# A change to a kernel

A Trainium2 kernel in Tile. Each change is traced through the code before it is run; then its result is given, and at the end why.

## The inputs

From the reference program:

~~~python
D_MODEL = 1024
BATCH = 1
SEQ = 2048
DEPTH = 1
GLA_HEADS = 4
GLA_VAL_WIDTH = D_MODEL // 2
GLA_DV = GLA_VAL_WIDTH // GLA_HEADS
GLA_DK = GLA_DV // 2
GLA_KEY_WIDTH = GLA_HEADS * GLA_DK
GLA_GATE_RANK = 16
GLA_TAU = 16.0
GLA_CHUNK = 64
ATT_WIDTH = D_MODEL - GLA_VAL_WIDTH
ATT_HEAD_DIM = 64
ATT_HEADS = ATT_WIDTH // ATT_HEAD_DIM
ROT_DIM = ATT_HEAD_DIM // 4
ROPE_THETA = 500000.0
DILATED_PATTERNS = ((128, 1), (512, 4), (2048, 16))
MIX_WIDTH = GLA_VAL_WIDTH + ATT_WIDTH
IN_WIDTH = 2 * GLA_KEY_WIDTH + 2 * GLA_VAL_WIDTH + 2 * GLA_GATE_RANK + 3 * ATT_WIDTH
MOE_GROUPS = 4
MOE_EXPERTS_PER_GROUP = 8
MOE_N_EXPERTS = MOE_GROUPS * MOE_EXPERTS_PER_GROUP
MOE_TOP_K = 2
MOE_D_FF = D_MODEL // 2
MOE_BLOCK = 128
EPS = 1e-6
NEG_INF = -1e30
kernel_name = 'hybrid_gla_dilated_attn_hier_moe'
_drawn_inputs = setup_inputs
def setup_inputs(seed: int = 0) -> dict:
    key = jax.random.key(seed)
    ks = jax.random.split(key, 18)
    def nrm(k, shape, scale):
        return jax.random.normal(k, shape, jnp.float32) * scale
    return {
        'x': nrm(ks[0], (BATCH, SEQ, D_MODEL), 1.0),
        'norm1_w': 1.0 + nrm(ks[1], (DEPTH, D_MODEL), 0.02),
        'w_in': nrm(ks[2], (DEPTH, D_MODEL, IN_WIDTH), D_MODEL ** -0.5),
        'gla_fwd_gate_w': nrm(ks[3], (DEPTH, GLA_GATE_RANK, GLA_KEY_WIDTH), GLA_GATE_RANK ** -0.5),
        'gla_fwd_gate_b': nrm(ks[4], (DEPTH, GLA_KEY_WIDTH), 0.1),
        'gla_bwd_gate_w': nrm(ks[5], (DEPTH, GLA_GATE_RANK, GLA_KEY_WIDTH), GLA_GATE_RANK ** -0.5),
        'gla_bwd_gate_b': nrm(ks[6], (DEPTH, GLA_KEY_WIDTH), 0.1),
        'gla_norm_w': 1.0 + nrm(ks[7], (DEPTH, GLA_DV), 0.02),
        'w_out': nrm(ks[8], (DEPTH, MIX_WIDTH, D_MODEL), MIX_WIDTH ** -0.5),
        'norm2_w': 1.0 + nrm(ks[9], (DEPTH, D_MODEL), 0.02),
        'router_group_w': nrm(ks[10], (DEPTH, D_MODEL, MOE_GROUPS), D_MODEL ** -0.5),
        'router_group_b': nrm(ks[11], (DEPTH, MOE_GROUPS), 0.01),
        'router_expert_w': nrm(ks[12], (DEPTH, MOE_GROUPS, D_MODEL, MOE_EXPERTS_PER_GROUP), D_MODEL ** -0.5),
        'router_expert_b': nrm(ks[13], (DEPTH, MOE_GROUPS, MOE_EXPERTS_PER_GROUP), 0.01),
        'expert_w_gate': nrm(ks[14], (DEPTH, MOE_N_EXPERTS, D_MODEL, MOE_D_FF), D_MODEL ** -0.5),
        'expert_w_up': nrm(ks[15], (DEPTH, MOE_N_EXPERTS, D_MODEL, MOE_D_FF), D_MODEL ** -0.5),
        'expert_w_down': nrm(ks[16], (DEPTH, MOE_N_EXPERTS, MOE_D_FF, D_MODEL), MOE_D_FF ** -0.5),
        'final_norm_w': 1.0 + nrm(ks[17], (D_MODEL,), 0.02),
    }
def setup_inputs(seed=0):
    import zlib
    import numpy as np
    out = dict(_drawn_inputs(seed))
    spreads = {}
    factors = {'router_group_b': 4.781, 'router_expert_b': 3.526, 'final_norm_w': 2.877}
    for name, (base, spread) in spreads.items():
        noise = np.random.default_rng([zlib.crc32(name.encode()), seed]).standard_normal(out[name].shape)
        drawn = base * np.exp(spread * noise) if base else spread * noise
        out[name] = __import__('jax').numpy.asarray(drawn.astype(out[name].dtype))
    for name, factor in factors.items():
        out[name] = (out[name] * factor).astype(out[name].dtype)
    return out
~~~

## The kernel

This version passes the check below. Parts that the changes do not touch are left out, as marked.

~~~python
import math
from contextlib import ExitStack
from itertools import zip_longest
import numpy as np
import concourse.bass as bass
import concourse.tile as tile
from concourse import mybir
from concourse.bass import ds
from concourse.masks import make_identity
from concourse._compat import with_exitstack
F32 = mybir.dt.float32
F32R = mybir.dt.float32r
# ... lines 13 to 16 left out
I8 = mybir.dt.int8
# ... lines 18 to 20 left out
PSUM = bass.MemoryType.PSUM
DRAM = bass.MemoryType.DRAM
P = 128
S = 2048
D = 1024
KD = D // P
NQ = 4
TQ = S // NQ
# ... lines 29 to 31 left out
NWIDE = 16
CAPX = 32
NGRP = NWIDE * CAPX // P
ROWS = P + CAPX
# ... lines 36 to 42 stand in the diff
    return ap.bitcast(F32)
def host_constants():
    t = np.arange(S, dtype=np.float32)
    inv = np.float32(500000.0) ** (-(np.arange(0, 16, 2, dtype=np.float32) / np.float32(16)))
    ang = t[:, None] * inv.astype(np.float32)[None, :]
    cos, sin = np.cos(ang).T.astype(np.float32), np.sin(ang).T.astype(np.float32)
    one, zero = np.ones((48, S), np.float32), np.zeros((48, S), np.float32)
# ... lines 50 to 53 left out
    amask = np.concatenate([band(np.arange(128), np.arange(256) - 64), band(np.arange(128), np.arange(128))], 1)
    return {"ropec": np.ascontiguousarray(ropec), "ropes": np.ascontiguousarray(ropes), "amask": amask}
@with_exitstack
def tile_trunk(ctx, tc, x, norm1_w, w_in, gfw, gfb, gbw, gbb, gnw, w_out, norm2_w, rgw, rgb, rew, reb,
               ewg, ewu, ewd, fnw, ropec, ropes, amask, out, upto=99, dump=None):
    nc = tc.nc
    V, A, G, T, SY = nc.vector, nc.scalar, nc.gpsimd, nc.tensor, nc.sync
    dr = ctx.enter_context(tc.tile_pool(name="dr", bufs=1, space=DRAM))
    scr = {}
    def scratch(name, shape, dt=F32):
        scr[name] = dr.tile(list(shape), dt, name="s_" + name)
        return scr[name]
    uS = [scratch("uhi", (NQ - 2, P, KD * TQ)), scratch("ulo", (NQ - 2, P, KD * TQ))]
    qS = scratch("q", (8, 130, S))
    khS, klS = scratch("khi", (8, 64, S)), scratch("klo", (8, 66, S))
    vS = scratch("v", (S, 512))
    gvS = scratch("gv", (S, 512))
# ... lines 71 to 77 stand in the diff
    hS = scratch("h", (S, D))
    uS2 = scratch("u2", (S, D))
    xS = scratch("xlist", (2, NE))
    cp = ctx.enter_context(tc.tile_pool(name="cp", bufs=1, reuse_waits="tile"))
    ident = cp.tile([P, P], F32, name="ident")
# ... lines 83 to 92 stand in the diff
    def twice(t):
        return bass.AP(tensor=t.tensor, offset=t.offset, ap=[[0, 2]] + list(t.ap))
    def finish():
# ... lines 96 to 98 left out
    def split(dst_hi, dst_lo, src):
        A.copy(dst_hi, src)
        V.tensor_tensor(dst_lo, src, f32(dst_hi), op=ALU.subtract)
    def w_stat(pm, u, w, m0, m):
        ps = pm.tile([P, 512], F32, name="psm")
        (uh, ul), (wh, wl) = u, w
        for k in range(KD):
            T.matmul(ps[:m], wh[:, k, m0:m0 + m], uh[:, k, :], start=(k == 0), stop=False)
# ... lines 107 to 128 stand in the diff
        return (lambda t: t[:, c::st][:, 128 * j:128 * j + 128]), (lambda t: t[:, c::st][:, k0:k1]), \
            am[:, k0 + off:k1 + off], k1 - k0
    def joint_lse(half, pS, lp):
        hs = slice(4 * half, 4 * half + 4)
        V_l = lp.tile([P, 3, 64], F32, name="lz")
        mine = lambda t: t.rearrange("p (a c) -> p a c", a=3)[:, :, 64 * half:64 * half + 64]
        A.activation(V_l, mine(zt), AF.Ln)
        V.tensor_tensor(V_l, V_l, mine(nm), op=ALU.subtract)
        ps = pS.tile([P, 512], F32, name="psS")
        for p in range(3):
            T.transpose(ps[0:64, p * P:p * P + P], V_l[:, p], ident)
        lt = lp.tile([64, 3, P], F32, name="lt")
        V.tensor_copy(lt, ps[0:64, 0:3 * P].rearrange("q (a t) -> q a t", a=3))
        for p in range(3):
# ... lines 143 to 149 stand in the diff
                SY.dma_start(R2[16 * h:16 * h + 16, p - 1, :].rearrange("s (c l) -> s c l", c=c),
                             lseS[p, 4 * half + h].rearrange("(c s l) -> s c l", c=c, s=16))
        yield
        for p, c in ((1, 4), (2, 16)):
            V.tensor_copy(R[:, p, :].rearrange("p (l c) -> p l c", c=c),
                          R2[:, p - 1, :].rearrange("p (c l) -> p l c", c=c))
        M = lp.tile([64, P], F32, name="M")
        V.tensor_tensor(M, R[:, 0], R[:, 1], op=ALU.max)
        V.tensor_tensor(M, M, R[:, 2], op=ALU.max)
        V.tensor_tensor(R, R, M[:, None, :].to_broadcast([64, 3, P]), op=ALU.subtract)
        A.activation(R, R, AF.Exp)
        Z = lp.tile([64, P], F32, name="Z")
        V.tensor_tensor(Z, R[:, 0], R[:, 1], op=ALU.add)
        V.tensor_tensor(Z, Z, R[:, 2], op=ALU.add)
        yield
        A.activation(Z, Z, AF.Ln)
        V.tensor_tensor(Z, Z, M, op=ALU.add)
        V.tensor_scalar(Z, Z, -8.0, None, op0=ALU.mult)
        Lh = lp.tile([64, P], F32R, name="Lh")
        Ll = lp.tile([64, P], F32R, name="Ll")
        split(Lh, Ll, Z)
        for i, t in ((0, Lh), (1, Ll)):
            SY.dma_start(qS[hs, 128 + i].rearrange("h (s t) -> h s t", s=16), f32(t))
# ... lines 173 to 186 stand in the diff
            ev = c1.enter_context(tc.tile_pool(name="ev", bufs=2, reuse_waits="tile"))
            xp = c1.enter_context(tc.tile_pool(name="xp", bufs=2, reuse_waits="tile"))
# ... lines 189 to 194 stand in the diff
                SY.dma_start(XT[q, i], xr[q * TQ + i * P:q * TQ + (i + 1) * P, :])
            def norm_tile(q, i):
                if i == 0:
                    U[q] = [up[q % 2].tile([P, KD, TQ], F32R, name=n) for n in ("uhi", "ulo")]
                xt = XT.pop((q, i))
                xs = xp.tile([P, D], F32, name="xs")
                ss = sm.tile([P, 1], F32, name="ss")
# ... lines 202 to 218 left out
            def att_pair(q, u, w, m, name, j, cs, sn):
                dh, dl = (qS[:, 64:128], qS[:, 0:64]) if name == "q" else (khS, klS[:, 0:64])
                ps = w_stat(pm, u, w, 128 * m, 128)
                hi = ev.tile([P, TQ], F32R, name="ehi")
                lo = ev.tile([P, TQ], F32R, name="elo")
# ... lines 224 to 232 left out
            def rope_load(q):
                ct = [ev.tile([P, 512], F32, name=n) for n in ("cs", "sn")]
                for t, src in zip(ct, (ropec, ropes)):
                    SY.dma_start(t, src[:, q * TQ:(q + 1) * TQ])
                return ct
            A.dma_start(n1b, row_bcast(norm1_w, D))
# ... lines 239 to 244 stand in the diff
                turn_tile(0, i, xs)
# ... lines 246 to 252 stand in the diff
                for n in range(8):
                    if len(wq) < 4 and n % 2 == 0:
                        wq.append(load_w(wa, (C_AQ, C_AQ, C_AK, C_AK)[n // 2 + 1] + 256 * ((n // 2 + 1) % 2), 256))
                    if q == 0:
                        G.dma_start(klS[:, 64:66, 256 * n:256 * n + 256], one)
                    if q + 1 < NQ:
                        if n % 2 == 0:
                            x_load(q + 1, n // 2)
                            xs = norm_tile(q + 1, n // 2)
# ... lines 262 to 274 stand in the diff
                G.dma_start(ulo.rearrange("p k t -> p (k t)"), uS[1][q])
                return uhi, ulo
            def feat_group(q, u, w, m0, m, dst, r0):
                ps = w_stat(pm, u, w, m0, m)
# ... lines 279 to 312 stand in the diff
                            maxima_load(h + 1)
                        ps = pS.tile([P, 512], F32, name="psS")
# ... lines 315 to 331 stand in the diff
            def all_maxima():
# ... lines 333 to 366 stand in the diff
    cw_ = ctx.enter_context(ExitStack())
    pb = [cw_.enter_context(tc.tile_pool(name=n, bufs=1, reuse_waits="tile")) for n in ("pb0", "pb1")]
# ... lines 369 to 380 stand in the diff
            for t, src in ((ak, twice(khS[h])), (aq, qS[h, 0:128]), (bk, klS[h]), (bq, qS[h, 64:130])):
                G.dma_start(t, src)
            return aq, ak, bq, bk
        def val_load(h, p):
            vt = vp.tile([P, 16, 64], F32, name="vt")
            cols = slice(64 * h, 64 * h + 64)
            if p == 0:
                SY.dma_start(vt, vS[:, cols].rearrange("(b p) n -> p b n", p=P))
            elif p == 1:
                for c in range(4):
                    SY.dma_start(vt[:, 4 * c:4 * c + 4], vS[:, cols].rearrange("(j p c) n -> c p j n", p=P, c=4)[c])
            else:
                SY.dma_start(vt, vS[:, cols].rearrange("(p c) n -> p c n", c=16))
            return vt
        def wout_load(k):
# ... lines 396 to 402 stand in the diff
            for h in range(8):
                for n, b in enumerate((7, 0, 1, 2, 3, 4, 5, 6)):
                    yield h, 0, [(0, b), (0, b + 8)], {5: [0], 7: [1]}.get(n, [])
# ... lines 406 to 410 left out
        def att_scores(h, p, blocks):
            if h not in ATT:
                ATT[h] = att_load(h)
            aq, ak, bq, bk = ATT[h]
            st = (1, 4, 16)[p]
            nj = S // st // P
            ps = psS.tile([P, 512], F32, name="psS")
# ... lines 418 to 431 left out
            for es in ([slice(0, len(blocks))] if same else [slice(i, i + 1) for i in range(len(blocks))]):
                lo, n, o = win[es.start]
                ne, n1 = es.stop - es.start, min(n, lo + 64) if p < 2 else 64
                A.activation(pv[:, es, 0:n], sv[:, es, o:o + n], AF.Exp, scale=0.125)
                G.affine_select(out=pv[:, es, 0:n1], in_=pv[:, es, 0:n1], pattern=[[0, ne], [1, n1]],
                                compare_op=ALU.is_ge, fill=0.0, base=64 - lo, channel_multiplier=-1)
                if n > n1:
                    G.affine_select(out=pv[:, es, n1:n], in_=pv[:, es, n1:n], pattern=[[0, ne], [-1, n - n1]],
                                    compare_op=ALU.is_ge, fill=0.0, base=64 + lo - n1, channel_multiplier=1)
            return pt
        def att_values(h, p, blocks, full, pt):
# ... lines 443 to 447 left out
            st = (1, 4, 16)[p]
# ... lines 449 to 462 left out
            for v_, pc, m, e, oc, n in order_:
                if m not in OUTS:
                    OUTS[m] = [psO.tile([P, 512], F32, name="pso"), [True, True]]
                po, first = OUTS[m]
                T.matmul(po[64 * e:64 * e + 64, oc:oc + n], v_, pt[:, pc:pc + n], start=first[e], stop=True,
                         skip_group_check=True)
                first[e] = False
            for m in full:
                po, _ = OUTS.pop(m)
# ... lines 472 to 480 left out
        def attention():
# ... lines 482 to 484 left out
            for t in range(len(steps) + LAG):
                if t < len(steps):
                    h, p, blocks, full = steps[t]
# ... lines 488 to 499 left out
                yield
                if t >= LAG:
                    att_values(*pend.pop(0))
            SY.dma_start(attS[384:512], ACC[3])
# ... lines 504 to 646 stand in the diff
            def gate_load(i4):
                sg = gs.tile([P, 4, P], F32, name="sg")
                SY.dma_start(sg, ggS[512 * i4:512 * i4 + 512, cols].rearrange("(i p) n -> p i n", p=P))
# ... lines 650 to 660 left out
                    V.scalar_tensor_tensor(oe[:, i], oe[:, i], vr[:, i:i + 1], sg[:, i], op0=ALU.mult, op1=ALU.mult)
            as_ = scores(0)
            yield
# ... lines 664 to 677 stand in the diff
            A.dma_start(*done)
        def both(a, b):
            live = [a, b]
            while live:
                for x in list(live):
                    try:
                        next(x)
# ... lines 685 to 697 stand in the diff
        for n, _ in enumerate(attention()):
            if n % 8 == 7:
# ... lines 700 to 709 stand in the diff
    iota32 = dp.tile([P, NE], F32, name="iota32")
    G.iota(iota32, pattern=[[1, NE]], base=0, channel_multiplier=0, allow_small_or_imprecise_dtypes=True)
    iotar = dp.tile([P, ROWS], F32, name="iotar")
    G.iota(iotar, pattern=[[1, ROWS]], base=0, channel_multiplier=0, allow_small_or_imprecise_dtypes=True)
    tok1 = dp.tile([P, 16], F32, name="tok1")
    G.iota(tok1, pattern=[[P, 16]], base=1, channel_multiplier=1, allow_small_or_imprecise_dtypes=True)
# ... lines 716 to 728 left out
    with ExitStack() as cc:
        wo = cc.enter_context(tc.tile_pool(name="wo", bufs=1, reuse_waits="tile"))
        mp = cc.enter_context(tc.tile_pool(name="mp", bufs=2, reuse_waits="tile"))
        rs_ = cc.enter_context(tc.tile_pool(name="rs", bufs=2, reuse_waits="tile"))
        pco = cc.enter_context(tc.tile_pool(name="pco", bufs=4, space=PSUM, reuse_waits="tile"))
        pct = cc.enter_context(tc.tile_pool(name="pct", bufs=2, space=PSUM, reuse_waits="tile"))
        pcr = cc.enter_context(tc.tile_pool(name="pcr", bufs=2, space=PSUM, reuse_waits="tile"))
        n2b = wo.tile([P, D], F32, name="n2b")
        SY.dma_start(n2b, row_bcast(norm2_w, D))
        wr = wo.tile([P, KD, 36], F32, name="wr")
# ... lines 739 to 746 left out
        G.affine_select(out=upper, in_=upper, pattern=[[1, P]], compare_op=ALU.is_gt, fill=0.0, base=0,
                        channel_multiplier=-1)
# ... lines 749 to 755 left out
        G.iota(eint, pattern=[[0, 1]], base=0, channel_multiplier=1)
        V.tensor_scalar(eint, eint, 31, None, op0=ALU.bitwise_and)
# ... lines 758 to 767 left out
        def mix_load(i):
            t0 = i * P
            at = mp.tile([P, 4, P], F32, name="at")
# ... lines 771 to 783 left out
        def mix_out(i):
            t0 = i * P
            xt, mh, ml = C.pop(i)
            po = [pco.tile([P, 512], F32, name="po") for _ in range(2)]
# ... lines 788 to 816 left out
        def route(i):
# ... lines 818 to 851 left out
            for kk in range(2):
                a_ = 2 * i + kk
# ... lines 854 to 903 left out
        for e, ps in ((0, pi), (1, pw)):
# ... lines 905 to 929 left out
    with ExitStack() as ce:
        wk = ce.enter_context(tc.tile_pool(name="wk", bufs=5, reuse_waits="tile"))
        xq = ce.enter_context(tc.tile_pool(name="xq", bufs=2, reuse_waits="tile"))
        hq = ce.enter_context(tc.tile_pool(name="hq", bufs=2, reuse_waits="tile"))
        pg = ce.enter_context(tc.tile_pool(name="pg", bufs=3, space=PSUM, reuse_waits="tile"))
        po_ = ce.enter_context(tc.tile_pool(name="po_", bufs=1, space=PSUM, reuse_waits="tile"))
        py = ce.enter_context(tc.tile_pool(name="py", bufs=2, space=PSUM, reuse_waits="tile"))
        ptp = ce.enter_context(tc.tile_pool(name="ptp", bufs=2, space=PSUM, reuse_waits="tile"))
        XT, XW, XG, UP, HM, DN, CH = {}, {}, {}, {}, {}, {}, {}
# ... lines 939 to 966 left out
            raw = wk.tile([P, 4, 512], F32, name="wraw", bufs=4)
# ... lines 968 to 982 left out
                UP[r].append(po_.tile([P, 512], F32, name="po") if r < NWIDE else None)
# ... lines 984 to 1033 left out
                    yp.append(po_.tile([P, 512], F32, name="po"))
# ... lines 1035 to 1115 left out
            V.tensor_reduce(t["ps"], big, axis=AX.X, op=ALU.add)
            V.scalar_tensor_tensor(t["ps"], iota32, 128.0, t["ps"], op0=ALU.mult, op1=ALU.add)
            G.dma_start(xS[0:1], t["ex"][0:1])
            G.dma_start(xS[1:2], t["ps"][0:1])
        for _ in range(AHEAD):
# ... lines 1121 to 1148 left out
    with ExitStack() as cx:
        xq = cx.enter_context(tc.tile_pool(name="xx", bufs=1, reuse_waits="tile"))
        px = cx.enter_context(tc.tile_pool(name="px", bufs=2, space=PSUM, reuse_waits="tile"))
# ... lines 1152 to 1215 left out
    with ExitStack() as cf:
        fp = cf.enter_context(tc.tile_pool(name="fp", bufs=6, reuse_waits="tile"))
# ... lines 1218 to 1234 left out
def kernel(**inputs):
# ... lines 1236 to 1240 left out
    for name, a in given:
        a = np.ascontiguousarray(a)
        arrays[f"in_{name}_dram"] = a
        args.append(nc.dram_tensor(f"in_{name}_dram", a.shape, mybir.dt.from_np(a.dtype), kind="ExternalInput").ap())
    args.append(nc.dram_tensor("out_0_dram", (1, S, D), F32, kind="ExternalOutput").ap())
# ... lines 1246 to 1249 left out
~~~

## The check

Each version is built for the chip and then run in the instruction-level simulator with its race detector on. The run must end, and the outputs must be finite and agree with the reference within bounds. A version can fail by a data race, a semaphore race, a deadlock, NaN or inf, wrong values, a read of memory that it has not written, or a refusal by the build. The simulator fills memory that was never written with NaN and refuses most reads of bytes that still belong to an earlier tile. Tile gives a tile its slot at its first write; tiles of one tag take their slots in the order in which the code first writes them, while other ready work may be reordered; a deadlock over slots is found when the kernel is built.

## Change 1, to the kernel above

~~~diff
--- before.py
+++ after.py
@@ -36,7 +36,12 @@
 NOROW = 1 << 20
 GLA_RATE = 0.85
 GLA_FIRST = 16
-ATT_LAG = 3
+ATT_LAG = 4
+GLA_PRIO = 0
+WRB = 3
+WOG = 0
+PPB = 5
+PSS, PSO, PSG = 4, 2, 2
 C_GQ, C_GK, C_GV, C_GG, C_LR = 0, 256, 512, 1024, 1536
 C_AQ, C_AK, C_AV = 1568, 2080, 2592
 def f32(ap):
@@ -71,7 +76,7 @@
     ggS = scratch("gg", (S, 512))
     gqS = scratch("gq", (256, S))
     gkS = scratch("gk", (256, S))
-    lrS = scratch("lr", (32, S))
+    lrS = scratch("lr", (96, S))
     lseS = scratch("lse", (3, 8, S))
     attS = scratch("att", (512, S))
     glaS = scratch("gla", (S, 512))
@@ -83,10 +88,7 @@
     make_identity(nc, ident)
     mhalf = cp.tile([P, 16], F32, name="mhalf")
     V.memset(mhalf, -0.5)
-    am = cp.tile([P, 384], F32, name="am")
     xr = x[0]
-    one = cp.tile([16, S // 8], F32, name="one")
-    V.memset(one, 1.0)
     def row_bcast(w, n):
         return bass.AP(tensor=w.tensor, offset=w.offset, ap=[[0, P], [1, n]])
     winr = w_in[0].rearrange("(k p) n -> p k n", p=P)
@@ -107,22 +109,22 @@
             T.matmul(ps[:m], wh[:, k, m0:m0 + m], ul[:, k, :], start=False, stop=False)
             T.matmul(ps[:m], wl[:, k, m0:m0 + m], uh[:, k, :], start=False, stop=(k == KD - 1))
         return ps
-    def x_stat(pm, u, w, i):
+    def x_stat(pm, u, w, i, n):
         ps = pm.tile([P, 512], F32, name="psm")
         (uh, ul), (wh, wl) = u, w
         sl = slice(i * P, (i + 1) * P)
         for k in range(KD):
-            T.matmul(ps[:, :256], uh[:, k, sl], wh[:, k, :], start=(k == 0), stop=False)
-            T.matmul(ps[:, :256], uh[:, k, sl], wl[:, k, :], start=False, stop=False)
-            T.matmul(ps[:, :256], ul[:, k, sl], wh[:, k, :], start=False, stop=(k == KD - 1))
+            T.matmul(ps[:, :n], uh[:, k, sl], wh[:, k, :n], start=(k == 0), stop=False)
+            T.matmul(ps[:, :n], uh[:, k, sl], wl[:, k, :n], start=False, stop=False)
+            T.matmul(ps[:, :n], ul[:, k, sl], wh[:, k, :n], start=False, stop=(k == KD - 1))
         return ps
     nm = cp.tile([P, 384], F32, name="nm")
     zt = cp.tile([P, 384], F32, name="zt")
     def duo(t, c):
         return t.rearrange("p (l c) -> p c l", c=16)[:, c - c % 2:c - c % 2 + 2, :]
-    def windows(p, b):
+    def windows(am, p, b):
         if p == 2:
-            return (lambda t: t[:, b::16]), (lambda t: duo(t, b)), am[:, 256:384], 128
+            return (lambda t: t[:, b::16]), None, am[:, 256:384], 128
         st, c, j, nj = (1, 0, b, 16) if p == 0 else (4, *divmod(b, 4), 4)
         k0, k1 = max(0, 128 * j - 64), min(128 * nj, 128 * j + 192)
         off = 64 - 128 * j
@@ -143,7 +145,7 @@
             SY.dma_start(lseS[p, hs].rearrange("h (b t) -> (h b) t", b=16), lt[:, p])
         yield
         R = lp.tile([64, 3, P], F32, name="R")
-        R2 = lp.tile([64, 2, P], F32, name="R2")
+        R2 = lp.tile([64, 3, P], F32, name="lt")
         SY.dma_start(R[:, 0, :], lseS[0, hs].rearrange("h (s t) -> (h s) t", s=16))
         for h in range(4):
             for p, c in ((1, 4), (2, 16)):
@@ -173,14 +175,16 @@
         yield
     with ExitStack() as ca:
         up = [ca.enter_context(tc.tile_pool(name=n, bufs=1, reuse_waits="tile")) for n in ("up0", "up1")]
-        wr = ca.enter_context(tc.tile_pool(name="wr", bufs=2, reuse_waits="tile"))
+        wr = ca.enter_context(tc.tile_pool(name="wr", bufs=WRB, reuse_waits="tile"))
         pm = ca.enter_context(tc.tile_pool(name="pm", bufs=4, space=PSUM, reuse_waits="tile"))
+        pool_w = {}
         def load_w(pool, c0, n):
-            raw = wr.tile([P, KD, 256], F32, name="wraw")
-            wh = pool.tile([P, KD, 256], F32R, name="wh")
-            wl = pool.tile([P, KD, 256], F32R, name="wl")
-            SY.dma_start(raw[:, :, :n], winr[:, :, c0:c0 + n])
-            split(wh[:, :, :n], wl[:, :, :n], raw[:, :, :n])
+            wh = pool.tile([P, KD, pool_w[pool]], F32R, name="wh")[:, :, :n]
+            wl = pool.tile([P, KD, pool_w[pool]], F32R, name="wl")[:, :, :n]
+            for k in range(0, KD, 2):
+                raw = wr.tile([P, 2, 288], F32, name="wraw")[:, :, :n]
+                SY.dma_start(raw, winr[:, k:k + 2, c0:c0 + n])
+                split(wh[:, k:k + 2], wl[:, k:k + 2], raw)
             return wh, wl
         with ExitStack() as c1:
             wa = c1.enter_context(tc.tile_pool(name="wa", bufs=4, reuse_waits="tile"))
@@ -189,6 +193,8 @@
             sm = c1.enter_context(tc.tile_pool(name="sm", bufs=4, reuse_waits="tile"))
             pt = c1.enter_context(tc.tile_pool(name="pt", bufs=2, space=PSUM, reuse_waits="tile"))
             n1b = sm.tile([P, D], F32, name="n1b", bufs=1)
+            one = sm.tile([16, S // 8], F32, name="one", bufs=1)
+            V.memset(one, 1.0)
             U, XT = {}, {}
             def x_load(q, i):
                 XT[q, i] = xp.tile([P, D], F32, name="xt", bufs=4)
@@ -239,6 +245,7 @@
             for i in range(4):
                 x_load(0, i)
             wq = []
+            pool_w[wa] = 256
             xs = norm_tile(0, 0)
             for i in range(4):
                 nxt = norm_tile(0, i + 1) if i < 3 else None
@@ -246,7 +253,6 @@
                 xs = nxt
                 if i == 1:
                     wq.append(load_w(wa, C_AQ, 256))
-            SY.dma_start(am, amask)
             for q in range(NQ):
                 cs, sn = rope_load(q)
                 xs = None
@@ -262,13 +268,65 @@
                         else:
                             turn_tile(q + 1, n // 2, xs)
                     att_pair(q, U[q], wq[n // 2], n % 2, "qk"[n // 4], n % 4, cs, sn)
+        cg = ctx.enter_context(ExitStack())
+        gr = cg.enter_context(tc.tile_pool(name="gr", bufs=1, side="right", reuse_waits="tile"))
+        w2 = gr.tile([96, 4, P], F32R, name="w2")
+        gb = gr.tile([P, 4], F32, name="gb")
+        rm = gr.tile([P, 512], BF16, name="rm")
+        GD = {}
+        def decay_constants():
+            raw = gr.tile([P, 2 * S], F32, name="tab")[0:96, 0:512].rearrange("r (g d) -> r g d", g=4)
+            V.memset(raw, 0.0)
+            for i in range(0, 96, 32):
+                SY.dma_start(raw[i:i + 16, :, 0:64], gfw[0].rearrange("r (g d) -> r g d", g=4))
+                SY.dma_start(raw[i + 16:i + 32, :, 64:128], gbw[0].rearrange("r (g d) -> r g d", g=4))
+            A.copy(w2, raw)
+            V.tensor_tensor(w2[32:64], raw[32:64], f32(w2[32:64]), op=ALU.subtract)
+            SY.dma_start(gb[0:64], gfb[0].rearrange("(g d) -> d g", g=4))
+            SY.dma_start(gb[64:128], gbb[0].rearrange("(g d) -> d g", g=4))
+            V.memset(rm, 1.0)
+            V.memset(rm[0:64, ::64], 0.0)
+            V.memset(rm[64:128, 63::64], 0.0)
+        def quarters():
+            return [slice(512 * c, 512 * c + 512) for c in range(4)]
+        def gla_decay(g, pS):
+            tab = gr.tile([P, 2 * S], F32, name="tab")
+            ta, tb = tab[:, 0:S], tab[:, S:2 * S]
+            for sl in quarters():
+                lr = gr.tile([96, 512], F32R, name="lr", bufs=2)
+                G.dma_start(lr, lrS[:, sl])
+                ps = pS.tile([P, 512], F32, name="psg")
+                T.matmul(ps, w2[:, g, :], lr, start=True, stop=True)
+                A.activation(ta[:, sl], ps, AF.Abs, bias=gb[:, g:g + 1])
+                V.tensor_scalar(tb[:, sl], ps, gb[:, g:g + 1], 0.0, op0=ALU.add, op1=ALU.min)
+                yield
+            for f, kw in ((AF.Exp, {"scale": -1.0}), (AF.Ln, {"bias": 1.0})):
+                for hf in range(2):
+                    A.activation(ta[:, 1024 * hf:1024 * hf + 1024], ta[:, 1024 * hf:1024 * hf + 1024], f, **kw)
+                    if f == AF.Exp:
+                        yield
+            dec = gr.tile([P, 32], F32, name="dec", bufs=2)
+            e3 = tb.rearrange("p (n t) -> p n t", t=64)
+            blocks = lambda t: t.rearrange("p (n t) -> p n t", t=64)
+            for sl in quarters():
+                G.tensor_tensor(tb[:, sl], tb[:, sl], ta[:, sl], op=ALU.subtract)
+                yield
+                for r, o in ((slice(0, 64), slice(None)), (slice(64, 128), slice(None, None, -1))):
+                    V.tensor_tensor_scan(ta[r, sl][:, o], rm[r, o], tb[r, sl][:, o], 0.0,
+                                         op0=ALU.mult, op1=ALU.add)
+                A.activation(tb[:, sl], ta[:, sl], AF.Exp, scale=1.0 / 16)
+                A.activation(ta[:, sl], ta[:, sl], AF.Exp, scale=-1.0 / 16)
+                yield
+            V.tensor_copy(dec[0:64], e3[0:64, :, 63])
+            V.tensor_copy(dec[64:128], e3[64:128, :, 0])
+            GD[g] = tab, dec
         with ExitStack() as c2:
             wp = c2.enter_context(tc.tile_pool(name="wp", bufs=2, reuse_waits="tile"))
             ev = c2.enter_context(tc.tile_pool(name="ev2", bufs=2, reuse_waits="tile"))
             lp = c2.enter_context(tc.tile_pool(name="lp", bufs=1, reuse_waits="tile"))
-            nw2 = ev.tile([P, 256], F32, name="nw2", bufs=1)
-            for i in range(2):
-                SY.dma_start(nw2[:, P * i:P * i + P], row_bcast(gnw, P))
+            nw2 = ev.tile([P, P], F32, name="nw2", bufs=1)
+            SY.dma_start(nw2, row_bcast(gnw, P))
+            pool_w[wp] = 288
             def load_quarter(q):
                 uhi, ulo = [up[1 - q].tile([P, KD, TQ], F32R, name=n) for n in ("uhi", "ulo")]
                 G.dma_start(uhi.rearrange("p k t -> p (k t)"), uS[0][q])
@@ -279,34 +337,54 @@
                 e = ev.tile([P, 512], F32, name="ef")
                 A.copy(e[:m], ps[:m])
                 G.dma_start(dst[r0:r0 + m, q * TQ:(q + 1) * TQ], e[:m])
-            def tok_group(q, u, w, dst, d0):
+            def low_rank(q, lt):
+                ps = pg1.tile([P, 512], F32, name="psg")
+                for i in range(4):
+                    T.transpose(ps[0:32, P * i:P * i + P], lt[:, i], ident)
+                hi, lo = [ev.tile([P, 512], F32, name="ef")[0:32] for _ in range(2)]
+                A.copy(hi.bitcast(F32R), ps[0:32])
+                V.tensor_tensor(lo, ps[0:32], hi, op=ALU.subtract)
+                for i, t in enumerate((hi, hi, lo)):
+                    G.dma_start(lrS[32 * i:32 * i + 32, q * TQ:(q + 1) * TQ], t)
+            def tok_group(q, u, w, dst, d0, n):
                 e = ev.tile([P, 4, 256], F32, name="et")
+                if n > 256:
+                    lt = ev.tile([P, 4, 32], F32, name="el", bufs=1)
                 for i in range(4):
-                    ps = x_stat(pm, u, w, i)
+                    ps = x_stat(pm, u, w, i, n)
+                    if n > 256:
+                        V.tensor_copy(lt[:, i], ps[:, 256:n])
                     if dst is ggS:
                         A.activation(e[:, i, :], ps[:, :256], AF.Silu)
                     else:
                         A.copy(e[:, i, :], ps[:, :256])
                         pump(2 if i < 2 else 1)
                 if dst is ggS:
-                    G.tensor_tensor(e, e, nw2[:, None, :].to_broadcast([P, 4, 256]), op=ALU.mult)
+                    eb = e.rearrange("p i (g n) -> p (i g) n", n=P)
+                    G.tensor_tensor(eb, eb, nw2[:, None, :].to_broadcast([P, 8, P]), op=ALU.mult)
                     pump(6)
+                if n > 256:
+                    low_rank(q, lt)
                 t0 = q * TQ
                 G.dma_start(dst[t0:t0 + TQ, d0:d0 + 256].rearrange("(i p) n -> p i n", p=P), e)
             pa = c2.enter_context(tc.tile_pool(name="pa", bufs=2, reuse_waits="tile"))
             sp = c2.enter_context(tc.tile_pool(name="sp", bufs=4, reuse_waits="tile"))
+            am = sp.tile([P, 384], F32, name="am", bufs=1)
+            SY.dma_start(am, amask)
             pS = c2.enter_context(tc.tile_pool(name="pS", bufs=3, space=PSUM, reuse_waits="tile"))
             MX = {}
+            KK = [pa.tile([P, 2, S], F32R, name=f"kk{i}", bufs=1) for i in range(2)]
+            for t in KK:
+                V.memset(f32(t)[0:64, 1], 0.0)
             def maxima_load(h):
                 aq = pa.tile([P, S], F32R, name="aq")
-                ak = pa.tile([P, S], F32R, name="ak")
-                bk = pa.tile([P, S], F32R, name="bk")
+                kk = KK[h % 2]
                 G.dma_start(aq, qS[h, 0:128])
-                G.dma_start(ak, twice(khS[h]))
-                G.dma_start(bk[64:128], klS[h, 0:64])
-                MX[h] = aq, ak, bk
+                G.dma_start(kk[:, 0], twice(khS[h]))
+                G.dma_start(kk[64:128, 1], klS[h, 0:64])
+                MX[h] = aq, kk
             def maxima(h):
-                aq, ak, bk = MX.pop(h)
+                aq, kk = MX.pop(h)
                 for p in range(3):
                     for b0 in range(0, 16, 2):
                         if p == 0 and b0 == 4 and h < 7:
@@ -315,17 +393,23 @@
                         blocks = []
                         for i in range(2):
                             b = b0 + i
-                            (qa, ka, ma, n) = windows(p, b)
+                            (qa, ka, ma, n) = windows(am, p, b)
                             o = ps[:, i * 256:i * 256 + (256 if p == 2 else n)]
-                            T.matmul(o, qa(aq), ka(ak), start=True, stop=False)
-                            T.matmul(o, qa(aq[64:128]), ka(bk[64:128]), start=False, stop=True)
-                            blocks.append((b, o[:, i * P:i * P + P] if p == 2 else o, ma, n))
+                            if p == 2:
+                                T.matmul(o, qa(aq), kk[:, :, b::16], start=True, stop=True)
+                            else:
+                                T.matmul(o, qa(aq), ka(kk[:, 0]), start=True, stop=False)
+                                T.matmul(o, qa(aq[64:128]), ka(kk[64:128, 1]), start=False, stop=True)
+                            blocks.append((b, o, ma, n))
                         for b, o, ma, n in blocks:
                             st = sp.tile([P, 256], F32, name="st")
                             col = p * 128 + h * 16 + b
+                            if p == 2:
+                                V.tensor_tensor(st[:, :n], o[:, 0:n], ma, op=ALU.add)
+                                o, ma = o[:, n:2 * n], st[:, :n]
                             V.tensor_tensor_reduce(st[:, :n], o, ma, scale=-0.125, scalar=3e38, op0=ALU.add, op1=ALU.min,
                                                    accum_out=nm[:, col:col + 1])
-                            je = sp.tile([P, 256], F32, name="je", bufs=2)
+                            je = sp.tile([P, 256], BF16, name="je", bufs=2)
                             A.activation(je[:, :n], st[:, :n], AF.Exp, bias=nm[:, col:col + 1], scale=-1.0,
                                          accum_out=zt[:, col:col + 1])
                         yield
@@ -333,34 +417,40 @@
                 for h in range(8):
                     yield from maxima(h)
             work1 = all_maxima()
+            decay_constants()
+            pg1 = c2.enter_context(tc.tile_pool(name="pg1", bufs=1, space=PSUM, reuse_waits="tile"))
+            decay0 = gla_decay(0, pg1)
             def pump(n):
                 for _ in range(n):
                     next(work1, None)
             jobs = []
             for q in (2, 3, 1, 0):
-                jobs += [(q, C_LR, 32, lrS, 0), (q, C_GQ, 256, gqS, None), (q, C_GK, 256, gkS, None)]
-                jobs += [(q, c0 + 256 * g, 256, dst, 256 * g)
-                         for c0, dst in ((C_GV, gvS), (C_AV, vS), (C_GG, ggS)) for g in range(2)]
+                jobs += [(q, C_GG + 256, 288, ggS, 256), (q, C_GG, 256, ggS, 0)]
+                jobs += [(q, C_GQ, 256, gqS, None), (q, C_GK, 256, gkS, None)]
+                jobs += [(q, c0 + 256 * g, 256, dst, 256 * g) for c0, dst in ((C_GV, gvS), (C_AV, vS)) for g in range(2)]
             maxima_load(0)
             nxt = load_w(wp, *jobs[0][1:3])
             for n, (q, c0, nc_, dst, d0) in enumerate(jobs):
                 w = nxt
-                if dst is lrS and q in (3, 1):
+                if nc_ > 256 and q in (3, 1):
                     U[q // 2] = load_quarter(q // 2)
-                if dst is lrS and q == 1:
+                if nc_ > 256 and q == 1:
                     lse = joint_lse(0, pS, lp)
                 if q == 1 and n % 2 == 0:
                     next(lse, None)
                 if n + 1 < len(jobs):
                     nxt = load_w(wp, *jobs[n + 1][1:3])
-                if dst is lrS:
-                    feat_group(q, U[q], w, 0, 32, dst, 0)
-                elif d0 is None:
+                if d0 is None:
                     for m in range(2):
                         feat_group(q, U[q], w, 128 * m, 128, dst, 128 * m)
                         pump(3)
                 else:
-                    tok_group(q, U[q], w, dst, d0)
+                    tok_group(q, U[q], w, dst, d0, nc_)
+                if q == 0 and nc_ == 256:
+                    for _ in range(3):
+                        next(decay0, None)
+            for _ in decay0:
+                pass
             pump(1000)
     if upto <= 1:
         return finish()
@@ -369,12 +459,12 @@
     WO = []
     with ExitStack() as cb:
         vp = cb.enter_context(tc.tile_pool(name="vp", bufs=3, reuse_waits="tile"))
-        pp = cb.enter_context(tc.tile_pool(name="pp", bufs=5, reuse_waits="tile"))
+        pp = cb.enter_context(tc.tile_pool(name="pp", bufs=PPB, reuse_waits="tile"))
         gp = cb.enter_context(tc.tile_pool(name="gp", bufs=1, reuse_waits="tile"))
         gs = cb.enter_context(tc.tile_pool(name="gs", bufs=2, reuse_waits="tile"))
-        psS = cb.enter_context(tc.tile_pool(name="psS", bufs=3, space=PSUM, reuse_waits="tile"))
-        psO = cb.enter_context(tc.tile_pool(name="psO", bufs=2, space=PSUM, reuse_waits="tile"))
-        psG = cb.enter_context(tc.tile_pool(name="psG", bufs=3, space=PSUM, reuse_waits="tile"))
+        psS = cb.enter_context(tc.tile_pool(name="psS", bufs=PSS, space=PSUM, reuse_waits="tile"))
+        psO = cb.enter_context(tc.tile_pool(name="psO", bufs=PSO, space=PSUM, reuse_waits="tile"))
+        psG = cb.enter_context(tc.tile_pool(name="psG", bufs=PSG, space=PSUM, reuse_waits="tile"))
         def att_load(h):
             aq, ak, bq, bk = [pb[h % 2].tile([P, S], F32R, name=n) for n in ("aq", "ak", "bq", "bk")]
             bq, bk = bq[0:66], bk[0:66]
@@ -396,7 +486,8 @@
             raw = vp.tile([P, D], F32, name="vt")
             SY.dma_start(raw, w_out[0, k * P:(k + 1) * P, :])
             t = pb[k // 4].tile([P, 2, D], F32R, name=("aq", "ak", "bq", "bk")[k % 4])
-            split(t[:, 0], t[:, 1], raw)
+            A.copy(t[:, 0], raw)
+            (G if k >= WOG else V).tensor_tensor(t[:, 1], raw, f32(t[:, 0]), op=ALU.subtract)
             WO.append(t)
         ATT, VAL, ACC, OUTS = {}, {}, {}, {}
         def att_steps():
@@ -504,143 +595,101 @@
             for k in range(4, 8):
                 wout_load(k)
                 yield
-        w2 = gp.tile([32, 4, P], F32, name="w2")
-        G.memset(w2, 0.0)
-        SY.dma_start(w2[0:16, :, 0:64], gfw[0].rearrange("r (g d) -> r g d", g=4))
-        SY.dma_start(w2[16:32, :, 64:128], gbw[0].rearrange("r (g d) -> r g d", g=4))
-        gb = gp.tile([P, 4], F32, name="gb")
-        SY.dma_start(gb[0:64], gfb[0].rearrange("(g d) -> d g", g=4))
-        SY.dma_start(gb[64:128], gbb[0].rearrange("(g d) -> d g", g=4))
-        rm = gp.tile([P, S], BF16, name="rm")
-        G.memset(rm, 1.0)
-        G.memset(rm[0:64].rearrange("p (n t) -> p n t", t=64)[:, :, 0:1], 0.0)
-        G.memset(rm[64:128].rearrange("p (n t) -> p n t", t=64)[:, :, 63:64], 0.0)
-        tri = gp.tile([P, 2, 4, P], I8, name="tri")
-        G.memset(tri, 0)
-        for ci in range(2):
-            blk = slice(64 * ci, 64 * ci + 64)
-            G.memset(tri[blk, :, :, blk], 1)
-        for f, cmul, step in ((0, -1, 1), (1, 1, -1)):
-            G.affine_select(out=tri[:, f], in_=tri[:, f], pattern=[[0, 4], [step, P]], compare_op=ALU.is_ge,
+        tri = gp.tile([P, 8, 64], I8, name="tri")
+        V.memset(tri, 1)
+        for e, cmul, step in ((0, -1, 1), (1, 1, -1)):
+            r = slice(64 * e, 64 * e + 64)
+            G.affine_select(out=tri[r], in_=tri[r], pattern=[[0, 8], [step, 64]], compare_op=ALU.is_ge,
                             fill=0.0, base=0, channel_multiplier=cmul)
         atb = []
         for i in range(2):
-            t = gp.tile([P, 4, P], F32, name=f"atb{i}")
-            G.memset(t, 0.0)
+            t = gp.tile([P, 8, 64], F32, name=f"atb{i}")
+            V.memset(t, 0.0)
             atb.append(t)
-        GD = {}
-        def quarters():
-            return [slice(512 * c, 512 * c + 512) for c in range(4)]
-        def gla_decay(g):
-            ta = gp.tile([P, S], F32, name="ta")
-            tb = gp.tile([P, S], F32, name="tb")
-            lrs = []
-            for c, sl in enumerate(quarters()):
-                lrs.append(gs.tile([32, 512], F32, name="lr"))
-                SY.dma_start(lrs[-1], lrS[:, sl])
-                if c:
-                    prev = quarters()[c - 1]
-                    yield from gla_gate(g, lrs[c - 1], ta[:, prev], tb[:, prev])
-            yield from gla_gate(g, lrs[3], ta[:, 1536:2048], tb[:, 1536:2048])
-            for f, kw in ((AF.Exp, {"scale": -1.0}), (AF.Ln, {"bias": 1.0})):
-                for hf in range(2):
-                    A.activation(ta[:, 1024 * hf:1024 * hf + 1024], ta[:, 1024 * hf:1024 * hf + 1024], f, **kw)
-                    if f == AF.Exp:
-                        yield
-            dec = gs.tile([P, 32], F32, name="dec")
-            e3 = tb.rearrange("p (n t) -> p n t", t=64)
-            for c, sl in enumerate(quarters()):
-                G.tensor_tensor(tb[:, sl], tb[:, sl], ta[:, sl], op=ALU.subtract)
-                yield
-                V.tensor_tensor_scan(ta[0:64, sl], rm[0:64, sl], tb[0:64, sl], 0.0, op0=ALU.mult, op1=ALU.add)
-                V.tensor_tensor_scan(ta[64:128, sl][:, ::-1], rm[64:128, sl][:, ::-1], tb[64:128, sl][:, ::-1], 0.0,
-                                     op0=ALU.mult, op1=ALU.add)
-                A.activation(tb[:, sl], ta[:, sl], AF.Exp, scale=1.0 / 16)
-                A.activation(ta[:, sl], ta[:, sl], AF.Exp, scale=-1.0 / 16)
-                yield
-            V.tensor_copy(dec[0:64], e3[0:64, :, 63])
-            V.tensor_copy(dec[64:128], e3[64:128, :, 0])
-            GD[g] = ta, tb, dec
-        def gla_gate(g, lr, a_, b_):
-            ps = psG.tile([P, 512], F32, name="psg")
-            T.matmul(ps, w2[:, g, :], lr, start=True, stop=True)
-            A.activation(a_, ps, AF.Abs, bias=gb[:, g:g + 1])
-            V.tensor_scalar(b_, ps, gb[:, g:g + 1], 0.0, op0=ALU.add, op1=ALU.min)
-            yield
-        def gla_states(g):
-            ta, tb, dec = GD[g]
+        mine = gp.tile([P, 2], F32, name="mine")
+        kbd = gp.tile([P, 32, 2, 64], F32, name="kbd")
+        V.memset(mine, 0.0)
+        for e in range(2):
+            r = slice(64 * e, 64 * e + 64)
+            V.memset(mine[r, e:e + 1], 1.0)
+            G.memset(kbd[r, :, 1 - e], 0.0)
+        def gla_prep(g):
+            tab, dec = GD[g]
+            ta, tb = tab[:, 0:S], tab[:, S:2 * S]
             rows = slice(64 * g, 64 * g + 64)
-            cols = slice(128 * g, 128 * g + 128)
             qd = gp.tile([P, S], F32, name="qd")
             ki = gp.tile([P, S], F32, name="ki")
             SY.dma_start(ki, twice(gkS[rows]))
             SY.dma_start(qd, twice(gqS[rows]))
-            v = gp.tile([P, 16, P], F32, name="gvt")
-            SY.dma_start(v, gvS[:, cols].rearrange("(i p) n -> p i n", p=P))
             yield
             yield
-            keT = tb.rearrange("p (i n) -> p i n", n=P)
-            for i4 in range(4 + 2):
-                if i4 < 4:
-                    sl = quarters()[i4]
-                    V.tensor_tensor(ki[:, sl], ki[:, sl], ta[:, sl], op=ALU.mult)
-                    G.tensor_tensor(ta[:, sl].rearrange("p (n t) -> p n t", t=64),
-                                    ki[:, sl].rearrange("p (n t) -> p n t", t=64),
-                                    dec[:, 8 * i4:8 * i4 + 8, None].to_broadcast([P, 8, 64]), op=ALU.mult)
-                    V.scalar_tensor_tensor(qd[:, sl], qd[:, sl], 0.125, tb[:, sl], op0=ALU.mult, op1=ALU.mult)
-                    yield
-                if i4 >= 2:
-                    i4 -= 2
-                    ps = psG.tile([P, 4, P], F32, name="psg")
-                    for i in range(4):
-                        ii = 4 * i4 + i
-                        T.transpose(ps[:, i, :], ta[:, ii * P:(ii + 1) * P], ident)
-                    A.copy(keT[:, 4 * i4:4 * i4 + 4], ps)
-                    yield
+            for i4 in range(4):
+                sl = quarters()[i4]
+                V.tensor_tensor(ki[:, sl], ki[:, sl], ta[:, sl], op=ALU.mult)
+                kv = ki[:, sl].rearrange("p (n t) -> p n t", t=64)
+                for e in range(2):
+                    r = slice(64 * e, 64 * e + 64)
+                    A.copy(kbd[r, 8 * i4:8 * i4 + 8, e], kv[r])
+                G.tensor_tensor(kv, kv, dec[:, 8 * i4:8 * i4 + 8, None].to_broadcast([P, 8, 64]), op=ALU.mult)
+                V.scalar_tensor_tensor(qd[:, sl], qd[:, sl], 0.125, tb[:, sl], op0=ALU.mult, op1=ALU.mult)
+                yield
+            keT = tab.rearrange("p (i c n) -> p i c n", c=2, n=P)
+            for i4 in range(4):
+                ps = psG.tile([P, 4, P], F32, name="psg")
+                for i in range(4):
+                    ii = 4 * i4 + i
+                    T.transpose(ps[:, i, :], ki[:, ii * P:(ii + 1) * P], ident)
+                A.activation(keT[:, 4 * i4:4 * i4 + 4, 0], ps, AF.Identity, scale=mine[:, 0:1])
+                V.tensor_scalar(keT[:, 4 * i4:4 * i4 + 4, 1], ps, mine[:, 1:2], None, op0=ALU.mult)
+                yield
+            GD[g] = qd, keT, dec
+        def gla_scan(g):
+            qd, keT, dec = GD[g]
+            cols = slice(128 * g, 128 * g + 128)
+            v = gp.tile([P, 32, P], F32, name="gvt")
+            for e in range(2):
+                SY.dma_start(v[64 * e:64 * e + 64], gvS[:, cols].rearrange("(n t) d -> t n d", t=64))
             ss = gp.tile([P, 32, P], F32, name="ss")
             V.memset(ss[0:64, 0], 0.0)
             V.memset(ss[64:128, 31], 0.0)
             GC = 4
             for n8 in range(0, 31, GC):
-                two = [psG.tile([P, GC // 2, P], F32, name="psg") for _ in range(2)]
+                kv4 = psG.tile([P, GC, P], F32, name="psg")
                 steps = range(n8, min(n8 + GC, 31))
                 for n in steps:
                     for e, nn in ((0, n), (1, 31 - n)):
-                        r = slice(64 * (nn % 2), 64 * (nn % 2) + 64)
-                        T.matmul(two[n % 2][64 * e:64 * e + 64, (n - n8) // 2, :],
-                                 keT[r, nn // 2, 64 * e:64 * e + 64], v[r, nn // 2, :], start=True, stop=True)
+                        T.matmul(kv4[64 * e:64 * e + 64, n - n8, :], keT[:, nn // 2, nn % 2, 64 * e:64 * e + 64],
+                                 v[:, nn, :], start=True, stop=True)
                 for n in steps:
-                    kv = two[n % 2][:, (n - n8) // 2, :]
+                    kv = kv4[:, n - n8, :]
                     V.scalar_tensor_tensor(ss[0:64, n + 1], ss[0:64, n], dec[0:64, n:n + 1], kv[0:64],
                                            op0=ALU.mult, op1=ALU.add)
                     m = 31 - n
                     V.scalar_tensor_tensor(ss[64:128, m - 1], ss[64:128, m], dec[64:128, m:m + 1], kv[64:128],
                                            op0=ALU.mult, op1=ALU.add)
                 yield
-            GD[g] = qd, ki, v, ss
+            GD[g] = qd, v, ss
         def gla_out(g):
-            qd, ki, v, ss = GD.pop(g)
+            qd, v, ss = GD.pop(g)
             cols = slice(128 * g, 128 * g + 128)
             def scores(i4):
-                at = [psG.tile([P, 4, P], F32, name="psg") for _ in range(2)]
-                for i in range(4):
-                    sl = slice((4 * i4 + i) * P, (4 * i4 + i + 1) * P)
-                    for e in range(2):
-                        r = slice(64 * e, 64 * e + 64)
-                        T.matmul(at[e][:, i, :], ki[r, sl], qd[r, sl], start=True, stop=True)
-                for e in range(2):
-                    V.copy_predicated(atb[e], tri[:, e], at[e])
-                as_ = gs.tile([P, 4, P], F32, name="as_")
-                V.tensor_tensor(as_, atb[0], atb[1], op=ALU.add)
-                return as_
-            def values(i4, as_):
+                sc = psG.tile([P, 8, 64], F32, name="psg")
+                for n in range(8):
+                    nn = 8 * i4 + n
+                    T.matmul(sc[:, n], kbd[:, nn].rearrange("p e s -> p (e s)"), qd[:, 64 * nn:64 * nn + 64],
+                             start=True, stop=True)
+                V.copy_predicated(atb[i4 % 2], tri, sc)
+                return atb[i4 % 2]
+            def values(i4, at):
                 po = psG.tile([P, 4, P], F32, name="psg")
                 for i in range(4):
-                    ii = 4 * i4 + i
-                    T.matmul(po[:, i, :], as_[:, i, :], v[:, ii, :], start=True, stop=False, skip_group_check=True)
-                    for ci in range(2):
-                        T.matmul(po[64 * ci:64 * ci + 64, i, :], qd[:, ii * P + 64 * ci:ii * P + 64 * ci + 64],
-                                 ss[:, 2 * ii + ci, :], start=False, stop=True, skip_group_check=True)
+                    for a in range(2):
+                        for ci in range(2):
+                            n = 2 * i + ci
+                            nn = 8 * i4 + n
+                            w, x = (qd[:, 64 * nn:64 * nn + 64], ss) if a else (at[:, n], v)
+                            T.matmul(po[64 * ci:64 * ci + 64, i, :], w, x[:, nn], start=(a == 0), stop=(a == 1),
+                                     skip_group_check=True)
                 oe = gs.tile([P, 4, P], F32, name="oe")
                 A.copy(oe, po)
                 return oe
@@ -664,14 +713,14 @@
             done = None
             for i4 in range(4):
                 sg = gate_load(i4)
+                nxt = scores(i4 + 1) if i4 < 3 else None
+                yield
                 oe = values(i4, as_)
+                as_ = nxt
                 if done:
                     A.dma_start(*done)
                 yield
-                if i4 < 3:
-                    as_ = scores(i4 + 1)
                 vr = gated(oe, sg)
-                yield
                 scaled(oe, vr, sg)
                 done = glaS[512 * i4:512 * i4 + 512, cols].rearrange("(i p) n -> p i n", p=P), oe
                 yield
@@ -685,13 +734,18 @@
                         yield
                     except StopIteration:
                         live.remove(x)
+        def gla_ready(g):
+            if g < 4:
+                if g:
+                    yield from gla_decay(g, psG)
+                yield from gla_prep(g)
         def all_gla():
-            yield from gla_decay(0)
+            yield from gla_ready(0)
             for g in range(4):
-                yield from gla_states(g)
-                yield from both(gla_out(g), gla_decay(g + 1) if g < 3 else iter(()))
+                yield from gla_scan(g)
+                yield from both(gla_out(g), gla_ready(g + 1))
         work2 = all_gla()
-        work3 = joint_lse(1, psS, gs)
+        work3 = joint_lse(1, psS, gp)
         for _ in range(GLA_FIRST):
             next(work2)
         cred = 0.0
@@ -700,10 +754,15 @@
                 next(work3, None)
             cred += GLA_RATE
             while cred >= 1:
-                next(work2, None)
+                if GLA_PRIO:
+                    with tc.high_priority(GLA_PRIO):
+                        next(work2, None)
+                else:
+                    next(work2, None)
                 cred -= 1
         for _ in work2:
             pass
+    cg.close()
     if upto <= 2:
         return finish()
     dp = ctx.enter_context(tc.tile_pool(name="dp", bufs=1, side="right", reuse_waits="tile"))
~~~

### Trace

**Step 1, the hunks.**
- Constants: `ATT_LAG` 3 to 4; `WRB`, `WOG`, `PPB`, and `PSS, PSO, PSG = 4, 2, 2`.
- `lrS` has 96 rows. `am` and `one` leave `cp`; `windows` takes `am`; `x_stat` takes `n`.
- `joint_lse`: `R2` takes tag `lt`.
- `load_w`: k-pair staging in `wr`, width from `pool_w`.
- New right-side pool `gr` (`w2`, `gb`, `rm`, `tab`, `lr`, `dec`), and `gla_decay` moved there with a three-part product.
- c2: 288-wide gate job, `low_rank`, `KK` pair, `je` BF16, PSUM pool `pg1`, new job order.
- cb: PSUM pools resized, `wout_load` subtraction on G, new `tri`, `atb`, `mine`, `kbd`, `gla_prep`, `gla_scan`, `gla_out`; `joint_lse(1, psS, gp)`; `cg.close()`.

**Step 2, PSUM.** In c2 `pm` 4, `pS` 3 and `pg1` 1 make 8 banks; c1's `pt` is already closed. In cb 4+2+2 is 8. Both fit exactly.

**Step 3, SBUF in c2.** Bytes per partition:
- `cp`: 512+64+1536+1536 = 3648.
- `up0`, `up1`: 65536. `wr`: 3·2304 = 6912.
- `gr`: 2048+32+1024+16384+4096+256 = 23840.
- `wp`: 4·9216 = 36864.
- `ev2`: 512+4096+8192+512 = 13312.
- `lp`: 768+1536+1536+4·512 = 5888.
- `pa`: 16384+32768 = 49152. `sp`: 4096+1024+1536 = 6656.

The sum is 211808. The Trainium skill's SBUF page leaves about 208 KiB usable, so about 1,000 bytes remain. The BF16 `je` and shared `lt` tag are needed for that. In cb the tiles of the left-out attention lines prevent a total.

**Step 4, `load_w`.** `pool_w[wa] = 256` precedes the first `load_w(wa, ...)`, and `pool_w[wp] = 288` the first with `wp`. For k = 0, 2, 4, 6 the raw tile rotates over three slots, and each trip's `split` releases it. All eight k rows are written for n columns, and the matmuls read only `:n`.

**Step 5, low rank.** Columns 1280 to 1567 hold the second gate half and then C_LR = 1536, so `ps[:, 256:288]` is the low rank. Four transposes fill `ps[0:32, 0:512]`. Rows of `lrS` become hi, hi, lo. `w2` rows are whi, then `raw - f32(w2)` in 32:64, then whi. The product is hi·whi + hi·wlo + lo·whi, as wanted. `lr` is loaded by `G.dma_start`, the queue that may cast to F32R. All four quarters are written before `decay0` first advances, since `q == 0 and nc_ == 256` follows the 288 job of q = 0. Seven such jobs give 21 advances for 14 yields, and a final loop drains the generator.

**Step 6, job order and pumps.** There are 32 jobs with six pumps each, 192, which equals 8 heads × 24. `joint_lse(0)` starts at n = 16 after 96 pumps, exactly four heads. It is advanced at n = 16, 18, 20, 22. It has four yields and the `qS` stores precede the fourth, so four advances issue everything. U[1] loads into `up0` when U[2] is finished, and U[0] into `up1` when U[3] is.

**Step 7, does the doubled `lt` tag deadlock?** With one buffer `R2` waits for `lt`'s stores to `lseS`; those stores wait on nothing of `R2`. It closes, in `lp` and in `gp`.

**Step 8, `KK`.** `aq` rows 0:64 are q lo and 64:128 q hi. For p == 2 the moving operand `kk[:, :, b::16]` is [128, 2, 128]: half 0 gives (qlo+qhi)·khi, half 1 gives qhi·klo provided rows 0:64 of it are zero. `V.memset(f32(t)[0:64, 1], 0.0)` writes them once and `maxima_load` never touches them. The vector engine adds half 0 to the mask, then half 1 to that, with one PSUM input each. The mask enters once. Could a load overwrite a live `kk`? Head h+1's load goes to the buffer of head h-1, whose reads are already issued and tracked. That zero write has dtype F32 under an F32R tile; whether a builder check objects, the Trainium skill does not say. Zero is exact either way.

**Step 9, `am` and `one`.** `am` is loaded in c2 before any `windows` call; `one` is memset in c1, and its printed reader is in c1.

**Step 10, `gla_decay`.** `raw` and `tab` share one slot; `raw`'s readers, `A.copy(w2, raw)` and the subtraction, come first. `rm` is 512 wide with resets at 0, 64, ... and, for the reverse half, 63, 127, .... Each quarter starts on a chunk border, so the shared mask is right.

**Step 11, `gla_prep`.** `kbd` copies read `ki` before the G multiply changes it. `keT` is [16, 2, 128] over all 4096 columns of `tab`; its first write comes after all four quarters have read `ta` and `tb`. `mine` leaves only chunk c's rows in `keT[:, i, c]`. `kbd`'s off blocks are zeroed and not rewritten.

**Step 12, `gla_scan`.** `v` holds each chunk's 64 tokens in both halves, so the 128-row product with the masked `keT` counts the chunk once. n8 = 0 covers n 0 to 3, n8 = 28 covers 28 to 30. Each matmul opens and closes alone in its columns, and clearing bits leaves earlier data intact.

**Step 13, `gla_out`.** `sc` partitions are (e, s). For e = 0 the mask keeps t ≥ s, for e = 1 s ≥ t, if the channel counts from the slice's first partition; the Trainium skill does not say, and that count is what an operand-relative channel would give. Masked places in `atb` stay zero. In `values`, i = 0: a = 0 starts ci = 0 in quadrants 0-1 and ci = 1 in quadrants 2-3, then a = 1 adds to each. Groups in different quadrants are independent by the PSUM page, so no partial sum is lost. The next i starts only after both groups have ended.

**Step 14, slots in `both`.** `gla_out` has 13 yields and ends on its 14th advance. `gla_ready` spends 14 yields in decay, so prep's `qd` and `ki` loads come on the 15th and its first `kbd` write on the 17th, after `values(3)`. `tab`'s new tile follows scan's last `keT` read. Two `psg` slots suffice, because each tile's reader is issued in the same step.

**Step 15, attention.** LAG 4 keeps five `pt` tiles, if `LAG` is `ATT_LAG`, and `pp` has five. The code of `VAL` is left out. `wout_load` on G reads and writes SBUF only. `cg.close()` follows the last `gr` use and precedes `dp`.

**Step 16, weighing.** No fault is established. The remaining doubts are cb's unseen space, the F32 zeros feeding an F32R matmul, and the channel origin in `tri[r]`. The riskiest new access is the moving read of `kk[0:64, 1]`, closed by `V.memset(f32(t)[0:64, 1], 0.0)`. The forecast is that the version passes, with a build refusal as the next likeliest result.

Verdict before the run: it passes the check (chance of passing: 77 in 100).

### Result

The version passed the check.

## Why change 1 passed

A near version was refused by the build:

~~~text
AssertionError: memset: ap has dtype dt.float32r, which MEMSET cannot write (the compiler back end fails NEFF generation with NCC_IXCG864, an ISA check); memset a float32 bitcast of the access pattern instead, ap.bitcast(dt.float32), which fills it with the constant's float32 bits (a float32r matmul truncates the low 12 mantissa bits of whatever the tile holds)
  line 1306, in kernel: tile_trunk(tc, *args)
  line 378, in tile_trunk: V.memset(t[0:64, 1], 0.0)
~~~

From that version to this one:

~~~diff
--- before.py
+++ after.py
@@ -376,5 +376,5 @@
             KK = [pa.tile([P, 2, S], F32R, name=f"kk{i}", bufs=1) for i in range(2)]
             for t in KK:
-                V.memset(t[0:64, 1], 0.0)
+                V.memset(f32(t)[0:64, 1], 0.0)
             def maxima_load(h):
                 aq = pa.tile([P, S], F32R, name="aq")
~~~

The most fragile spot is the low half of each `KK` tile. For p == 2, `T.matmul(o, qa(aq), kk[:, :, b::16], start=True, stop=True)` contracts all 128 rows, so `kk[0:64, 1]` enters every result. `maxima_load` writes only `kk[:, 0]` and `kk[64:128, 1]`. Without a zero fill those rows would be unwritten: the simulator holds memory that was never written as NaN, and refuses the read if the bytes still belong to an earlier tile (not run).

`V.memset(f32(t)[0:64, 1], 0.0)` fills them once per tile, before any load, and no later printed line writes them. The half then adds exactly q-hi times k-lo, and the mask enters once through `st`.

The fill must also be legal. The near version wrote `V.memset(t[0:64, 1], 0.0)`, with `t` of dtype F32R, and the build refused it: "ap has dtype dt.float32r, which MEMSET cannot write". The only differing line adds `f32(...)`, whose body is `return ap.bitcast(F32)`, the remedy the message names. The rule comes from the message, which cites a back-end ISA check (NCC_IXCG864). The message adds that an F32R matmul truncates low mantissa bits, which leaves zero unchanged.

On a chip. No chip run of this version is shown, and a pass in the simulator leaves that open.

The trace in hindsight. The forecast was right. Step 8 decided it: it found the unwritten half, its one writer and the matmul that reads it. Step 8 left open whether "a builder check objects" to the dtype. The result settles that the float32 view is accepted, and the near message shows that the check exists and rejects the F32R view. Step 13's channel origin in `tri[r]` rested on a guess; a passing comparison supports it. Step 3 could not total the cb space, and step 15 assumed `LAG` is `ATT_LAG`; the build accepted the space, while the unseen lines stay unseen. Recounted: 211808 bytes with about 1,000 spare, 192 pumps, 21 advances for 14 yields, 13 yields in `gla_out`.

To carry over. When a change widens an F32R matmul operand over rows that no load fills, find the line that zeroes them and, if it is a memset of the F32R tile itself, check that it does not write a float32r pattern (a float32 bitcast serves), since MEMSET cannot write float32r.
